# A change to a kernel

A Trainium2 kernel in Tile. Each change is traced through the code before it is run; then its result is given, and at the end why.

## The inputs

From the reference program:

~~~python
D_MODEL = 1024
BATCH = 1
SEQ = 512
DEPTH = 2
GRID_W = 64
CTX_LEN = 256
HEAD_DIM = 64
MIX_GROUP_WIDTH = D_MODEL // 2
ROPE_THETA = 10000.0
BLOCK_Q = 128
NORM_EPS = 1e-6
NEG_INF = -1e30
MLP_HIDDEN = 4 * D_MODEL
A_HEADS = MIX_GROUP_WIDTH // HEAD_DIM
A_KV_HEADS = A_HEADS // 4
B_HEADS = MIX_GROUP_WIDTH // HEAD_DIM
B_WIDTH = B_HEADS * HEAD_DIM
B_DECAY_LORA = 64
B_AAA_LORA = 64
B_GATE_LORA = 128
B_GN_EPS = 64e-5
B_IN = 3 * B_WIDTH + 2 * B_DECAY_LORA + 2 * B_AAA_LORA + B_GATE_LORA
C_HEADS = MIX_GROUP_WIDTH // HEAD_DIM
C_KV_HEADS = C_HEADS // 4
WINDOW = 128
D_HEAD_DIM = 64
D_HEADS = MIX_GROUP_WIDTH // D_HEAD_DIM
D_INNER = D_HEADS * D_HEAD_DIM
D_GROUPS = 2
D_STATE = 128
D_CONV = 5
D_XBC = D_INNER + 2 * D_GROUPS * D_STATE
CHUNK = 128
N_EVEN = (DEPTH + 1) // 2
N_ODD = DEPTH // 2
AB_SIZES = (A_HEADS * HEAD_DIM, A_KV_HEADS * HEAD_DIM, A_KV_HEADS * HEAD_DIM, B_IN)
AB_IN = sum(AB_SIZES)
CD_IN = sum(CD_SIZES)
F32 = jnp.float32
~~~

The reference program's inputs, by name, type and shape:

~~~text
x: float32 [1, 512, 1024]
c: float32 [1, 1024]
ctx: float32 [1, 256, 1024]
c_ctx: float32 [1024]
w_mod: float32 [2, 1024, 6144]
b_mod: float32 [2, 6144]
norm_mix: float32 [2, 1024]
norm_mlp: float32 [2, 1024]
w_out: float32 [2, 1024, 1024]
mlp_w1: float32 [2, 1024, 4096]
mlp_w2: float32 [2, 4096, 1024]
final_norm: float32 [1024]
ab_w_in: float32 [1, 1024, 2688]
a_q_norm: float32 [1, 64]
a_k_norm: float32 [1, 64]
b_mu_prev: float32 [1, 1920]
b_mu_next: float32 [1, 1920]
b_w0: float32 [1, 2, 512]
b_w2: float32 [1, 2, 64, 512]
b_a0: float32 [1, 2, 512]
b_a2: float32 [1, 2, 64, 512]
b_g2: float32 [1, 128, 512]
b_k_k: float32 [1, 512]
b_k_a: float32 [1, 512]
b_r_k: float32 [1, 8, 64]
b_ln_w: float32 [1, 512]
b_ln_b: float32 [1, 512]
cd_w_in: float32 [1, 1024, 2320]
c_sink: float32 [1, 8]
d_conv_w: float32 [1, 5, 1024]
d_conv_b: float32 [1, 1024]
d_dt_bias: float32 [1, 2, 8]
d_A_log: float32 [1, 2, 8]
d_D: float32 [1, 8]
d_norm_w: float32 [1, 512]
~~~

## The kernel

This version passes the check below. Parts that the changes do not touch are left out, as marked.

~~~python
import math
from contextlib import ExitStack
import numpy as np
import concourse.bass as bass
import concourse.tile as tile
from concourse import mybir
from concourse._compat import with_exitstack
F32 = mybir.dt.float32
F32R = mybir.dt.float32r
AF = mybir.ActivationFunctionType
ALU = mybir.AluOpType
AX = mybir.AxisListType
PSUM = bass.MemoryType.PSUM
DRAM = bass.MemoryType.DRAM
P = 128
D = 1024
KT = 8
NCTX = 256
NLAT = 512
NT = NCTX + NLAT
NTT = NT // P
# ... lines 22 to 25 left out
C = 32
NCH = NT // C
NB = NT // 64
WINDOW = 128
CTX_SEG = (0, NCTX, 1)
LAT_SEG = (NCTX, NLAT, 0)
HALVES = (slice(0, 64), slice(64, 128))
# ... lines 33 to 39 left out
class Cols:
    def __init__(self):
        self.at, self.parts, self.n = {}, [], 0
# ... lines 43 to 45 left out
        self.at[name] = (self.n, a.shape[1])
# ... lines 47 to 49 left out
        return np.ascontiguousarray(np.concatenate(self.parts, axis=1))
# ... lines 51 to 60 left out
    same = (p[:, None] // 64 == p[None, :] // 64).astype(f)
# ... lines 62 to 76 left out
    head, slot = p // 64, (p // 32) % 2
# ... lines 78 to 96 left out
def parameters(i):
# ... lines 98 to 103 left out
    c.add("kn", np.concatenate([i["a_k_norm"][0]] * 2))
    c.add("mup", feat(i["b_mu_prev"][0]))
    c.add("mun", feat(i["b_mu_next"][0]))
    c.add("w0", feat(i["b_w0"][0]))
    c.add("a0", feat(i["b_a0"][0]))
    c.add("kkw", feat(i["b_k_k"][0]))
    c.add("ka", feat(i["b_k_a"][0]))
    c.add("rk", feat(i["b_r_k"][0].reshape(-1)))
    c.add("lnw", feat(i["b_ln_w"][0]))
    c.add("lnb", feat(i["b_ln_b"][0]))
# ... lines 114 to 118 left out
    def rows(a):
        return np.broadcast_to(np.asarray(a).reshape(1, -1), (P, np.asarray(a).size))
    c.add("sink", rows(i["c_sink"][0]))
    c.add("dtb", rows(i["d_dt_bias"][0]))
    c.add("alog", rows(i["d_A_log"][0]))
    c.add("dskip", rows(i["d_D"][0]))
    return c
QPERM = np.concatenate([np.concatenate([np.arange(64) + 64 * h, np.arange(64) + 64 * (h + 4)]) for h in range(4)])
YPERM = np.arange(512).reshape(2, 2, 2, 64).transpose(0, 2, 1, 3).reshape(-1)
# ... lines 128 to 130 left out
def pack(i):
    i = {k: np.asarray(v) for k, v in i.items()}
# ... lines 133 to 137 left out
    o["lora"] = np.stack([i["b_w2"][0].reshape(P, 512), i["b_a2"][0].reshape(P, 512), i["b_g2"][0]])
# ... lines 139 to 146 left out
    o["win0"] = tiles_k(w[:, np.concatenate(cols)])
# ... lines 148 to 151 left out
    o["windt"] = np.ascontiguousarray(w[:, 2304:].reshape(KT, P, 16).transpose(1, 0, 2).reshape(P, KT * 16))
    rows = [np.concatenate([QPERM, 512 + n]) for n in (YPERM, np.arange(512))]
    o["wout"] = np.stack([tiles_k(i["w_out"][l][rows[l]]) for l in range(2)])
    o["w1"] = np.stack([tiles_k(i["mlp_w1"][l]) for l in range(2)])
# ... lines 156 to 162 stand in the diff
    V, A, G, T = nc.vector, nc.scalar, nc.gpsimd, nc.tensor
    def pool(name, bufs=1, space=bass.MemoryType.SB, stack=ctx, side="left"):
        waits = "pool" if space == DRAM else "tile"
        return stack.enter_context(tc.tile_pool(name=name, bufs=bufs, space=space, side=side, reuse_waits=waits))
    uid = [0]
    def u(s):
        uid[0] += 1
        return f"{s}_{uid[0]}"
# ... lines 171 to 177 left out
    def K(name, a=0, n=None):
        s, w = cc.at[name]
        return cst[:, s + a:s + (w if n is None else a + n)]
    def Q(name, a=0, n=None):
        s, w = pc.at[name]
        return par[:, s + a:s + (w if n is None else a + n)]
    ident, ones = K("ident"), K("ones")
    banks = {}
    def psum_pool(stack, side="left", **tags):
        for tag, v in tags.items():
            banks[tag] = v if isinstance(v, str) else (pool(u(f"ps_{tag}"), 1, PSUM, stack, side),) + v + (tag,)
    def psum(tag, name):
        if isinstance(banks[tag], str):
            tag = banks[tag]
        v = banks[tag]
        if isinstance(v, list):
            v.append(v.pop(0))
            v = v[0]
        p, bufs, n, tag = v
        return p.tile([P, 512 * n], F32, tag=tag, name=u(name), bufs=bufs)
    def split(hi, lo, src, lo_eng=None):
        A.activation(out=hi, in_=src, func=AF.Copy)
        (lo_eng or V).tensor_tensor(out=lo, in0=src, in1=hi.bitcast(F32), op=ALU.subtract)
    def weight(src, n=1024, pool=None):
        raw = wp.tile([P, 1024], F32, tag="wraw", name=u("wraw"), bufs=3)[:, 0:n]
        nc.sync.dma_start(raw, src)
        hi = (pool or wp).tile([P, 1024], F32R, tag="whi", name=u("whi"), bufs=3 if pool else 2)[:, 0:n]
# ... lines 205 to 212 stand in the diff
            for j, k in enumerate(ks):
                for ps, (wh, wl), w0 in items:
# ... lines 215 to 221 stand in the diff
        V.tensor_scalar(out=out, in0=tmp, scalar1=1.0, scalar2=0.5, op0=ALU.add, op1=ALU.mult)
    mhalf = cp.tile([P, 48], F32, name="mhalf")
    V.memset(mhalf, -0.5)
    def rsqrt(out, in_, scale, eps, n):
        V.tensor_scalar(out=out, in0=in_, scalar1=scale, scalar2=eps, op0=ALU.mult, op1=ALU.add)
        G.tensor_tensor(out=out, in0=out, in1=mhalf[:, 0:n], op=ALU.pow)
    modp = pool("mod")
    modT = modp.tile([P, 2, 48, 2], F32, name="modT")
    cs = modp.tile([P, KT, 32], F32, name="cs")
    V.memset(cs, 0.0)
    csg = modp.tile([P, KT * 2], F32, name="csg")
# ... lines 233 to 240 stand in the diff
                    wm = wp.tile([P, 1024], F32, tag="wraw", name=u("wmod"), bufs=3)
                    nc.sync.dma_start(wm, t["wmod"][3 * l + j - 1, k, n])
                for m in range(2):
                    r, c = 64 * n + 32 * m, slice(512 * m, 512 * m + 512)
                    if small is not None:
                        half = small.tile([P, 512], F32, tag="wm", name=u("wmod"), bufs=2)
                        nc.sync.dma_start(half, t["wmod"][3 * l + j - 1, k, n][:, c])
                    T.matmul(ps[r:r + 32, :], lhsT=cs[:, k, :], rhs=wm[:, c] if small is None else half,
                             start=k == 0, stop=k == KT - 1, tile_position=(0, r))
            yield
        if small is None:
            rows = wp.tile([P, 1024], F32, tag="wraw", name=u("mrows"), bufs=3)[:, 0:512]
# ... lines 253 to 259 stand in the diff
            out=modT[:, l, 16 * j:16 * j + 16, :].rearrange("p (n b) v -> p n b v", b=4),
            in0=pt.rearrange("p (b n r) -> p n b r", b=4, n=4)[:, :, :, 0:2],
            in1=Q("bmod", 48 * l + 16 * j, 16).rearrange("p (n b) -> p n b", b=4).unsqueeze(3).to_broadcast([P, 4, 4, 2]),
            op=ALU.add)
    def first_modulation(q, np_):
        ps = psum("mod", "mod")
        for kp in range(KT // 2):
            wm = np_.tile([P, 1024], F32, tag="wm", name=u("wmod"), bufs=6)
            nc.sync.dma_start(wm, t["wmod0"][q, kp])
            for j in range(2):
                k = 2 * kp + j
                for r in range(4):
                    T.matmul(ps[32 * r:32 * r + 32, 0:P], lhsT=cs[:, k, :], rhs=wm[:, 512 * j + P * r:512 * j + P * r + P],
                             start=k == 0, stop=k == KT - 1, tile_position=(0, 32 * r))
        rows = np_.tile([P, P], F32, tag="mrows", name=u("mrows"), bufs=2)
        V.tensor_copy(out=rows, in_=ps[:, 0:P])
        pt = psum("s", "modt")
        T.transpose(pt[:, 0:P], rows, ident)
        ks = slice(2 * q, 2 * q + 2)
        V.tensor_tensor(out=modT[:, 0, 0:16, :].rearrange("p (s k) v -> p s k v", s=2)[:, :, ks],
                        in0=pt[:, 0:P].rearrange("p (s k r) -> p s k r", s=2, k=2)[:, :, :, 0:2],
                        in1=Q("bmod", 0, 16).rearrange("p (s k) -> p s k", s=2)[:, :, ks].unsqueeze(3).to_broadcast([P, 2, 2, 2]),
                        op=ALU.add)
    def steps(*gens):
        for g in gens:
            for _ in g:
                yield
    def advance(gen):
        next(gen, None)
    def norm_scale(l, which, wname, a=None, k=0, n=KT):
        if a is None:
            a = modp.tile([P, KT, 2], F32, name=u("nscale"))
        V.scalar_tensor_tensor(out=a[:, k:k + n], in0=modT[:, l, 8 * which + k:8 * which + k + n, :], scalar=1.0,
                               in1=Q(wname, 8 * l + k, n).unsqueeze(2).to_broadcast([P, n, 2]),
                               op0=ALU.add, op1=ALU.mult)
        return a
    def mod(l, which, k, v):
        return modT[:, l, 8 * which + k, v:v + 1]
    onesr = cp.tile([P, P], F32R, name="onesr")
    V.tensor_copy(out=onesr, in_=ones)
    def add_squares(np_, acc, x, k, s, eng=G):
        ts = slice(s[0], s[0] + s[1])
        if k == 0:
            A.activation(out=acc[:, ts], in_=x[:, k, ts], func=AF.Square)
            return
        sq = np_.tile([P, NT], F32, tag="nsq", name=u("nsq"), bufs=2)
        A.activation(out=sq[:, ts], in_=x[:, k, ts], func=AF.Square)
        (V if k == KT - 1 else eng).tensor_tensor(out=acc[:, ts], in0=acc[:, ts], in1=sq[:, ts], op=ALU.add)
    def rms_rows(np_, acc, s, tag):
# ... lines 309 to 317 left out
        for j in (0, 1):
            V.tensor_tensor(out=dg[:, j, 0:n, :], in0=ident.unsqueeze(1).to_broadcast([P, n, P]),
                            in1=rr[j].bitcast(F32).unsqueeze(2).to_broadcast([P, n, P]), op=ALU.mult)
        bc = psum(tag, "nbc")[:, 0:n * P]
        for j in (0, 1):
            T.matmul(bc, lhsT=onesr, rhs=dg[:, j, 0:n, :], start=j == 0, stop=j == 1)
        return bc
    def norm_tile(np_, x, bc, a, l, shift, hh, hl, s, k, eng):
        ts = slice(s[0], s[0] + s[1])
        y = np_.tile([P, NT], F32, tag="ny", name=u("ny"), bufs=2)[:, ts]
        V.scalar_tensor_tensor(out=y, in0=x[:, k, ts], scalar=a[:, k, s[2]:s[2] + 1], in1=bc, op0=ALU.mult, op1=ALU.mult)
        A.activation(out=hh[:, k, ts], in_=y, func=AF.Identity, bias=mod(l, shift, k, s[2]))
        if eng is V:
            V.scalar_tensor_tensor(out=hl[:, k, ts], in0=y, scalar=mod(l, shift, k, s[2]),
                                   in1=hh[:, k, ts].bitcast(F32), op0=ALU.add, op1=ALU.subtract)
        else:
            G.tensor_scalar(out=y, in0=y, scalar1=mod(l, shift, k, s[2]), scalar2=None, op0=ALU.add)
            G.tensor_tensor(out=hl[:, k, ts], in0=y, in1=hh[:, k, ts].bitcast(F32), op=ALU.subtract)
    def norm_mod(np_, x, acc, a, l, shift, hh, hl, s, tag):
# ... lines 337 to 343 stand in the diff
    arD = [dr.tile([NTT, P, 4, 256], F32, name=f"arD{d}") for d in (0, 1)]
    kbD = [dr.tile([NTT, P, 4, 256], F32, name=f"kbD{d}") for d in (0, 1)]
    vD = dr.tile([NT, 2, 4, 64], F32, name="vD")
    g1D = dr.tile([4, P, NT], F32, name="g1D")
    g2D = dr.tile([4, P, NT], F32, name="g2D")
    oD = dr.tile([KT, P, NT], F32, name="oD")
    ttD = dr.tile([3, P, 1024], F32, name="ttD")
    rwp = pool("rwkv", stack=s0)
# ... lines 352 to 358 stand in the diff
        muc = rwp.tile([P, 15], F32, name="muc")
        V.tensor_tensor(out=muc, in0=Q("mup"), in1=Q("mun"), op=ALU.add)
        V.tensor_scalar(out=muc, in0=muc, scalar1=-1.0, scalar2=1.0, op0=ALU.mult, op1=ALU.add)
        with ExitStack() as sx:
            xp = pool("x0", stack=sx)
            x0 = xp.tile([P, KT, NT], F32, name="x0")
            with tc.high_priority():
                for k in range(KT):
                    (nc.sync if k % 2 else nc.scalar).dma_start(x0[:, k, :], t["x"][:, k * NT:(k + 1) * NT])
                acc = xp.tile([P, NT], F32, name="acc0")
                for k in range(KT):
                    for s in SEGS:
                        add_squares(xp, acc, x0, k, s, V)
                rb = xp.tile([P, NT], F32, name="rb")
                for s, tag in zip(SEGS, ("s", "l")):
                    A.activation(out=rb[:, s[0]:s[0] + s[1]], in_=rms_rows(xp, acc, s, tag), func=AF.Copy)
            a0 = modp.tile([P, KT, 2], F32, name="nscale")
            items = []
            for q in range(4):
                with tc.high_priority():
                    first_modulation(q, xp)
                    norm_scale(0, 1, "nmix", a0, 2 * q, 2)
                    for k in (2 * q, 2 * q + 1):
# ... lines 382 to 388 stand in the diff
                    nc.sync.dma_start(cst[:, 256:cc.n], t["const"][:, 256:cc.n])
            lead = [i[0] for i in items]
        ap = pool("a", stack=sa)
        aq = pool("a_last", stack=sa)
        lor = ap.tile([P, 3, 512], F32, name="lor")
        nc.scalar.dma_start(lor, t["lora"].rearrange("a p n -> p a n"))
        LORA = {"w2": lor[:, 0], "a2": lor[:, 1], "g2": lor[:, 2]}
        scan = ap.tile([P, 256], F32, name="scan")
        G.memset(scan, 1.0)
        G.memset(scan[:, ::C], 0.0)
        wah = ap.tile([P, 2, 8], F32, name="wah")
        for n, nm in enumerate(("w0", "a0")):
            V.tensor_scalar(out=wah[:, n], in0=Q(nm), scalar1=0.5, scalar2=None, op0=ALU.mult)
# ... lines 402 to 440 stand in the diff
        with tc.high_priority():
            wd = shifted(0, "wd", 1, lead[0], True)
        with tc.high_priority():
            ad = shifted(1, "ad", 1, lead[1])
            gd = shifted(2, "gd", 1, lead[2])
        A.activation(out=wd, in_=wd, func=AF.Tanh)
# ... lines 447 to 457 stand in the diff
        def load_k(p):
            k = shifted(3 + 3 * p, "fk", 2)
            sq = temp("sq")
            A.activation(out=sq, in_=k, func=AF.Square, scale=Q("kkw", p, 1))
            kps = psum("s", "kksum")
            token_sums(kps, 0, sq)
            kr = aq.tile([P, 12], F32, tag="kr", name=u("kr"), bufs=2)
# ... lines 465 to 490 stand in the diff
            V.tensor_tensor(out=a, in0=a, in1=kk, op=ALU.mult)
            kd.append(kd_)
            for n in range(0, NT, 256):
                V.tensor_tensor_scan(sg[:, n:n + 256], scan, sg[:, n:n + 256], 0.0, ALU.mult, ALU.add)
            e = ap.tile([P, NCH, C + 1], F32, tag="e", name=u("e"), bufs=2)
            ei = ap.tile([P, NCH, C + 1], F32, tag="ei", name=u("ei"), bufs=1)
            G.memset(e[:, :, 0:1], 1.0)
            G.memset(ei[:, :, 0:1], 1.0)
            A.activation(out=e[:, :, 1:C + 1], in_=ch(sg), func=AF.Exp, scale=-DECAY)
            A.activation(out=ei[:, :, 1:C + 1], in_=ch(sg), func=AF.Exp, scale=DECAY)
            A.activation(out=DD[d][:, p, :], in_=e[:, :, C], func=AF.Copy)
            ar = ap.tile([P, NCH, 2, C], F32, tag="ar", name=u("ar"), bufs=2)
            kb = ap.tile([P, NCH, 2, C], F32, tag="kb", name=u("kb"), bufs=2)
            inc, exc = slice(1, C + 1), slice(0, C)
# ... lines 505 to 509 left out
            V.tensor_tensor(out=ar[:, :, 1, :], in0=ch(kk), in1=fa_, op=ALU.mult)
            G.tensor_tensor(out=kb[:, :, d, :], in0=ch(kd_), in1=fb_, op=ALU.mult)
            V.tensor_tensor(out=kb[:, :, 1 - d, :], in0=ch(a), in1=fb_, op=ALU.mult)
            nc.sync.dma_start(arD[d][:, :, p, :].rearrange("i q c -> q i c"),
                                ar.rearrange("q (i c) s t -> q i (c s t)", i=NTT))
            nc.sync.dma_start(kbD[d][:, :, p, :].rearrange("i q c -> q i c"),
                                kb.rearrange("q (i c) s t -> q i (c s t)", i=NTT))
            mats.append((d, ar, kb))
        def tail(p, kd):
            r, v = rs_[p], vs[p]
            V.tensor_tensor(out=kd[0], in0=kd[0], in1=kd[1], op=ALU.add)
# ... lines 521 to 541 stand in the diff
            G.memset(n, 0.0)
            G.memset(n.rearrange("p a b -> p (a b)")[:, ::33], 1.0)
            tmp = aq.tile([P, 256], F32, tag="it", name=u("it"), bufs=1)
# ... lines 545 to 584 stand in the diff
            rsqrt(rr, sums[:, 0:12], 1.0 / 64, EPS, 12)
            lat = dst[:, NCTX:NT]
            pr = psum("l", "rot")[:, 0:512]
            T.matmul(pr, lhsT=K("perm"), rhs=lat, start=True, stop=True)
            rs = temp("rs")[:, 0:NLAT]
            V.tensor_tensor(out=rs, in0=pr, in1=K("sin"), op=ALU.mult)
            V.tensor_tensor(out=lat, in0=lat, in1=K("cos"), op=ALU.mult)
# ... lines 592 to 614 stand in the diff
        for p in range(4):
            kd, mats = [], []
            body(p, 0, kd, mats)
            if p < 3:
                load_k(p + 1)
            body(p, 1, kd, mats)
# ... lines 621 to 623 left out
            tail(p, kd)
            if p < 3:
                load_v(p + 1)
            for f in fillers[p]:
                f()
        for _ in mods:
            pass
    with ExitStack() as sb:
        psum_pool(sb, sc=(1, 2), pt=(2, 1), po=(1, 1), ch=(1, 1), zy=(2, 1))
        tp = pool("attention", stack=sb, side="right")
# ... lines 634 to 637 left out
        vtok = tp.tile([P, NTT, P], F32, name="vtok")
        nc.sync.dma_start(vtok, vaD)
        for g in (0, 1):
            kraw = wp.tile([P, 1024], F32R, tag="whi", name=u("kraw"), bufs=2)[:, 0:NT].bitcast(F32)
# ... lines 642 to 651 left out
        for n in range(3):
            G.memset(kbd[n], 0.0)
            V.tensor_tensor(out=ari[n].rearrange("p a c n -> p (a c) n")[:, :, 64:128], in0=ident[:, 0:64].unsqueeze(1).to_broadcast([P, 8, 64]),
                            in1=ident[:, 64:128].unsqueeze(1).to_broadcast([P, 8, 64]), op=ALU.add)
# ... lines 656 to 669 left out
        yacc = bp.tile([P, NTT, 2, 4, 64], F32, name="yacc")
        seen = set()
        turn = [0]
        def prepare(b):
# ... lines 674 to 693 left out
            def run():
                zks = {}
                for d in (0, 1):
# ... lines 697 to 703 left out
                    for m in (0, 1):
# ... lines 705 to 709 left out
                        pv = ps.rearrange("p (n x) -> p n x", x=P)
# ... lines 711 to 779 left out
        def outputs(state, win, j, vu):
            blk, ars, zs, _ = win
# ... lines 782 to 789 left out
            for d in (0, 1):
                i, c1, c = blk[d] // 2, blk[d] % 2, 1 - j if d else j
                dst = yacc[HALVES[c], i, c1].rearrange("p a e -> p (a e)")
                src = py[HALVES[d], 0:256]
# ... lines 794 to 806 left out
        def finish(tiles, ggs):
# ... lines 808 to 810 left out
            for j, i in enumerate(tiles):
# ... lines 812 to 815 left out
                sq = bp.tile([P, 8, 64], F32, tag="ysq", name=u("ysq"), bufs=1)
# ... lines 817 to 822 left out
            for j, i in enumerate(tiles):
# ... lines 824 to 826 left out
                pt = psum("zy", "yt")
# ... lines 828 to 839 left out
        def attend(qi, keys):
            kt0, kt1 = keys
            c0, c1 = 256 + P * kt0, 256 + P * kt1
            po = psum("po", "po")
            qr = wp.tile([P, 1024], F32R, tag="whi", name=u("qr"), bufs=2).bitcast(F32).rearrange("p (g j c) -> p g j c", g=2, j=4)
            for g in (0, 1):
                for o in HALVES:
                    nc.sync.dma_start(qr[o, g], qD[0:4, HALVES[g], P * qi:P * qi + P].rearrange("j q c -> q j c"))
            qs = wp.tile([P, 1024], F32R, tag="wlo", name=u("qs"), bufs=2).rearrange("p (g j c) -> p g j c", g=2, j=4)
            A.activation(out=qs, in_=qr, func=AF.Copy)
            V.tensor_tensor(out=qs[64:128], in0=qr[64:128], in1=qs[64:128].bitcast(F32), op=ALU.subtract)
            for g in (0, 1):
                r = HALVES[g]
                prob = []
                for j in range(4):
                    ps = psum("sc", "sc")
                    for s in SEGS:
                        if s[0] >= P * kt1:
                            continue
                        for m, kx in enumerate((kh, kl)):
                            T.matmul(ps[:, cols2(s)], lhsT=qs[:, g, j, :], rhs=kx[:, g, s[0]:s[0] + s[1]], start=m == 0, stop=m == 1)
                    st = tp.tile([P, 4], F32, tag="st", name=u("st"), bufs=6)
                    V.tensor_reduce(out=st[:, 0:1], in_=ps[:, c0:c1], op=ALU.max, axis=AX.X)
                    sc = sq8[:, qi, 2 * j + g:2 * j + g + 1]
                    V.tensor_scalar(out=st[:, 1:2], in0=st[:, 0:1], scalar1=sc, scalar2=-1.0, op0=ALU.mult, op1=ALU.mult)
                    pr = tp.tile([P, NT], F32, tag="prob", name=u("prob"), bufs=5)
                    pv = pr[:, 0:c1 - c0]
                    A.activation(out=pv, in_=ps[:, c0:c1], func=AF.Exp, scale=sc, bias=st[:, 1:2], accum_out=st[:, 2:3])
                    V.reciprocal(out=st[:, 3:4], in_=st[:, 2:3])
                    V.tensor_scalar(out=pv, in0=pv, scalar1=st[:, 3:4], scalar2=None, op0=ALU.mult)
                    prob.append(pr)
                    yield
                for kt in range(kt0, kt1):
                    pt = psum("pt", "pt")
                    for j in range(4):
                        T.transpose(pt[:, P * j:P * j + P], prob[j][:, P * (kt - kt0):P * (kt - kt0) + P], ident)
                    pts = tp.tile([P, 512], F32, tag="pts", name=u("pts"), bufs=2)
                    if kt % 2:
                        V.tensor_copy(out=pts, in_=pt)
                    else:
                        A.activation(out=pts, in_=pt, func=AF.Copy)
                    T.matmul(po[r, :], lhsT=vtok[:, kt, r], rhs=pts, start=kt == kt0, stop=kt == kt1 - 1, tile_position=(0, 64 * g))
                    yield
            o = tp.tile([P, 4, P], F32, tag="oa", name=u("oa"), bufs=1)
            A.activation(out=o.rearrange("p a c -> p (a c)"), in_=po, func=AF.Copy)
            nc.scalar.dma_start(oD[0:4, :, P * qi:P * qi + P].rearrange("a q c -> q a c"), o)
        def state_mixing(fill):
            state = None
            done = iter(())
            win, todo = prepare(0)
            for _ in todo:
                pass
            for b in range(NB):
                cur = win
# ... lines 894 to 896 left out
                if b < NB - 1:
                    win, todo = prepare(b + 1)
                for j in (0, 1):
                    with tc.high_priority():
                        vu, new = step(state, 2 * b + j, cur, j)
                    advance(fill)
                    outputs(state, cur, j, vu)
                    advance(fill)
                    state = new
                    for _ in range(3):
                        advance(todo)
                        advance(fill)
                    advance(done)
                if tiles:
# ... lines 911 to 917 stand in the diff
        for _ in attention:
            pass
    s0.close()
    xlp = pool("xlat", side="right")
    xl = xlp.tile([P, KT, NLAT], F32, name="xl")
    xc = xlp.tile([P, KT, NCTX], F32, name="xc")
# ... lines 924 to 927 left out
    class Stream:
        def __getitem__(self, ix):
            p, k, ts = ix
            if ts.start < NCTX:
                assert ts.stop <= NCTX
                return xc[p, k, ts]
            return xl[p, k, slice(ts.start - NCTX, ts.stop - NCTX)]
    x = Stream()
    class Latent:
        def __init__(self, t):
            self.t = t
        def __getitem__(self, ix):
            p, k, ts = ix
            return self.t[p, k, slice(ts.start - NCTX, ts.stop - NCTX)]
    def update(l, which, x, ps, m, segs):
        for s in segs:
            xs = x[:, m, s[0]:s[0] + s[1]]
            V.scalar_tensor_tensor(out=xs, in0=ps[:, cols2(s)], scalar=mod(l, which, m, s[2]), in1=xs, op0=ALU.mult, op1=ALU.add)
    def output_projection(l, x, half, pair, segs, then=None):
        for m in range(KT):
            w = weight(t["wout"][l, m][:, 512 * half:512 * half + 512], 512)
# ... lines 949 to 953 left out
    def load_o(mp, pair, half, segs):
        for s in segs:
            ts = slice(s[0], s[0] + s[1])
            for k in range(4):
                o = mp.tile([P, NT], F32, tag="relu", name=u("oload"), bufs=2)[:, 0:s[1]]
                nc.sync.dma_start(o, oD[4 * half + k][:, ts])
                split(pair[0][:, k, ts], pair[1][:, k, ts], o)
    def mlp(mp, md, l, x, segs, hh, hl, parts, square, then, side=iter(())):
        t0, t1 = segs[0][0], segs[-1][0] + segs[-1][1]
        ts = slice(t0, t1)
        for g in range(MLPG):
            dh, dl = dpair(md, g)
            for js in ((0, 1), (2,), (3,)) if g == 0 else ((0,), (1,), (2,), (3,)):
                items = []
                for j in js:
                    items.append((psum("w", "m1"), weight(t["w1"][l, 4 * g + j]), 0))
                    advance(side)
                product(items, hh, hl, range(KT), [(s,) for s in parts] if len(js) > 1 else (segs,))
                for j, it in zip(js, items):
                    r = mp.tile([P, NT], F32, tag="relu", name=u("relu"), bufs=2)
                    A.activation(out=r[:, ts], in_=it[0][:, 256 + t0:256 + t1], func=AF.Relu)
                    A.activation(out=r[:, ts], in_=r[:, ts], func=AF.Square)
                    split(dh[:, j, ts], dl[:, j, ts], r[:, ts])
            last = g == MLPG - 1
            for part in [(s,) for s in parts] if last else (segs,):
# ... lines 979 to 992 left out
    with ExitStack() as sc:
        psum_pool(sc, w=(3, 2), s=(1, 1), mod=(1, 1))
# ... lines 995 to 1002 left out
        scale = norm_scale(0, 4, "nmlp")
# ... lines 1004 to 1010 left out
        mods = steps(*(modulation(1, j) for j in range(3)))
# ... lines 1012 to 1025 left out
    with ExitStack() as sh:
        psum_pool(sh, w=(2, 2), l="pt", s="pt")
        sp = pool("l1", stack=sh)
        def temp(name):
            return sp.tile([P, NT], F32, tag="temp", name=u(name), bufs=3)
        def project(segs, *ns):
            items = [(psum("w", "win"), weight(t["win1"][n]), 0) for n in ns]
# ... lines 1033 to 1035 left out
        V.tensor_scalar(out=cw[:, 0:40], in0=Q("convw"), scalar1=0.5, scalar2=None, op0=ALU.mult)
        V.tensor_scalar(out=cw[:, 40:48], in0=Q("convb"), scalar1=0.5, scalar2=None, op0=ALU.mult)
        def conv(n, segs, dst):
# ... lines 1039 to 1049 left out
            sg = temp("sig")
            A.activation(out=sg[:, t0:t1], in_=f[:, t0:t1], func=AF.Tanh)
            V.scalar_tensor_tensor(out=dst, in0=sg[:, t0:t1], scalar=1.0, in1=f[:, t0:t1], op0=ALU.add, op1=ALU.mult)
        def to_tokens(src, dst, tag="l"):
# ... lines 1054 to 1063 left out
        def rotary1(dst, ps):
            raw = temp("rraw")
# ... lines 1066 to 1072 left out
        pk, pv = project(SEGS, 8, 9)
        kf1 = temp("kf1")
        A.activation(out=kf1[:, 0:NCTX], in_=pk[:, 256:512], func=AF.Copy)
# ... lines 1076 to 1082 left out
        A.activation(out=vr, in_=pv[:, 256:1024], func=AF.Copy)
# ... lines 1084 to 1096 left out
        ps = psum("w", "dt")
# ... lines 1098 to 1103 left out
        V.tensor_copy(out=dr_[0:16], in_=ps[0:16, 256:1024])
        pt = psum("s", "dtT")
# ... lines 1106 to 1108 left out
        def small(name):
# ... lines 1110 to 1113 left out
        V.tensor_tensor(out=dt, in0=pt[:, 0:96].rearrange("p (i c) -> p i c", c=16), in1=rows6("dtb"), op=ALU.add)
        A.activation(out=w1, in_=dt, func=AF.Abs)
        A.activation(out=w1, in_=w1, func=AF.Exp, scale=-1.0)
        V.tensor_scalar(out=w2_, in0=w1, scalar1=2.0, scalar2=None, op0=ALU.add)
        V.reciprocal(out=w2_, in_=w2_)
        V.tensor_tensor(out=w1, in0=w1, in1=w2_, op=ALU.mult)
        V.tensor_tensor(out=w2_, in0=w1, in1=w1, op=ALU.mult)
        V.tensor_scalar(out=w3, in0=w2_, scalar1=2.0 / 17, scalar2=None, op0=ALU.mult)
        for n in (15, 13, 11, 9, 7, 5, 3):
            V.scalar_tensor_tensor(out=w3, in0=w3, scalar=2.0 / n, in1=w2_, op0=ALU.add, op1=ALU.mult)
        V.scalar_tensor_tensor(out=w3, in0=w3, scalar=2.0, in1=w1, op0=ALU.add, op1=ALU.mult)
        V.scalar_tensor_tensor(out=dt, in0=dt, scalar=0.0, in1=w3, op0=ALU.max, op1=ALU.add)
        am = sp.tile([P, 16], F32, name="am")
        A.activation(out=am, in_=Q("alog"), func=AF.Exp)
        V.tensor_scalar(out=am, in0=am, scalar1=-1.0, scalar2=None, op0=ALU.mult)
        V.tensor_tensor(out=dta, in0=dt, in1=am.unsqueeze(1).to_broadcast(N6), op=ALU.mult)
        pt = psum("s", "acs")
# ... lines 1131 to 1137 left out
        V.tensor_scalar(out=nacs, in0=acs, scalar1=-1.0, scalar2=None, op0=ALU.mult)
        A.activation(out=eacs, in_=acs, func=AF.Exp)
        A.activation(out=cdec, in_=sums[:, 2], func=AF.Exp)
        V.tensor_tensor(out=wst, in0=sums[:, 2], in1=acs, op=ALU.subtract)
        A.activation(out=wst, in_=wst, func=AF.Exp)
        V.tensor_tensor(out=wst, in0=wst, in1=dt, op=ALU.mult)
        def attend1(qi):
# ... lines 1145 to 1147 left out
            po = psum("po", "po")
            for g in (0, 1):
                r = slice(64 * g, 64 * g + 64)
                prob = []
                for j in range(4):
# ... lines 1153 to 1168 left out
                    pv = pr[:, 0:256 + P * n]
# ... lines 1170 to 1176 left out
                for m, kt in enumerate(kts):
                    pt = psum("pt", "pt")
# ... lines 1179 to 1188 left out
            pv = po.rearrange("p (a c) -> p a c", c=P)
            A.activation(out=oh, in_=pv, func=AF.Copy)
            V.tensor_tensor(out=ol, in0=pv, in1=oh.bitcast(F32), op=ALU.subtract)
        attention = steps(*(attend1(qi) for qi in range(2, NTT)))
# ... lines 1193 to 1196 left out
        def project_z(half):
            ps = psum("w", "z")
            for n in (0, 1):
                wh, wl = weight(t["winz"][half, n])
                for i in range(4):
                    ts = slice(NCTX + P * i, NCTX + P * i + P)
# ... lines 1203 to 1228 left out
    with ExitStack() as si:
        hps.close()
        psum_pool(si, yd=(1, 1), ss=(2, 1), pt2=(1, 1))
# ... lines 1232 to 1259 left out
        def own(i):
            ts = slice(P * (i - 2), P * (i - 2) + P)
# ... lines 1262 to 1295 left out
        def rest(i):
            ts = slice(P * (i - 2), P * (i - 2) + P)
            y = ys[i]
            for d in (0, 1):
                po = psum("ss", "yo")
# ... lines 1301 to 1308 left out
            for g in (0, 1):
                sq = sp.tile([P, 256], F32, tag="gsq", name=u("gsq"), bufs=1)
# ... lines 1311 to 1315 left out
            pt = psum("ss", "yT")
# ... lines 1317 to 1329 left out
        todo, before = states(), iter(())
# ... lines 1331 to 1338 left out
        for _ in before:
            go(1)
        for _ in attention:
            pass
    with ExitStack() as so:
        psum_pool(so, w2=(1, 2))
# ... lines 1345 to 1347 left out
    with ExitStack() as se:
        psum_pool(se, s=(1, 1), mod=(1, 1), w=(3, 2))
# ... lines 1350 to 1355 left out
        scale = norm_scale(1, 4, "nmlp")
# ... lines 1357 to 1360 left out
        def to_out(s):
            ts = slice(s[0] - NCTX, s[0] - NCTX + s[1])
            bc = rms_rows(mp, acc, s, "s" if s[0] == NCTX else "mod")
# ... lines 1364 to 1384 left out
~~~

## The check

Each version is built for the chip and then run in the instruction-level simulator with its race detector on. The run must end, and the outputs must be finite and agree with the reference within bounds. A version can fail by a data race, a semaphore race, a deadlock, NaN or inf, wrong values, a read of memory that it has not written, or a refusal by the build. The simulator fills memory that was never written with NaN and refuses most reads of bytes that still belong to an earlier tile. Tile gives a tile its slot at its first write; tiles of one tag take their slots in the order in which the code first writes them, while other ready work may be reordered; a deadlock over slots is found when the kernel is built.

## Change 1, to the kernel above

~~~diff
--- before.py
+++ after.py
@@ -156,7 +156,11 @@
     w2 = i["mlp_w2"].reshape(2, MLPG, 4, P, 4, 2, P)
     o["w2"] = np.ascontiguousarray(w2.transpose(0, 1, 4, 3, 5, 2, 6).reshape(2, MLPG, 4, P, 1024))
     return o
-MODS = [0]*3+[1]*20
+INVS = 'GVV'
+FILL = '[[],[q_[3]],[q_[2]],[aqk,avv,q_[0],q_[1]]]'
+AMODS = [1,2]
+BMODS = []
+MODS = [1]*30
 @with_exitstack
 def tile_trunk(ctx: ExitStack, tc: tile.TileContext, t: dict, out, cc: Cols, pc: Cols):
     nc = tc.nc
@@ -205,8 +209,18 @@
         lo = (pool or wp).tile([P, 1024], F32R, tag="wlo", name=u("wlo"), bufs=3 if pool else 2)[:, 0:n]
         split(hi, lo, raw)
         return hi, lo
+    SEGS = (CTX_SEG, LAT_SEG)
     def cols2(seg):
         return slice(256 + seg[0], 256 + seg[0] + seg[1])
+    class Split:
+        def __init__(self, tag, name):
+            self.parts = {s[0]: psum(tag, name)[:, 0:s[1]] for s in SEGS}
+        def __call__(self, s):
+            return self.parts[s[0]]
+    def part(ps, s):
+        return ps(s) if isinstance(ps, Split) else ps[:, cols2(s)]
+    def tokens(s):
+        return slice(s[0], s[0] + s[1])
     def product(items, xh, xl, ks, segs, first=True, last=True, k0=0):
         n = len(ks)
         for sg in segs:
@@ -215,7 +229,7 @@
                     c = slice(w0 + 128 * (k0 + j), w0 + 128 * (k0 + j + 1))
                     for q, (a, b) in enumerate(((wh, xh), (wh, xl), (wl, xh))):
                         for s in sg:
-                            T.matmul(ps[:, cols2(s)], lhsT=a[:, c], rhs=b[:, k, s[0]:s[0] + s[1]],
+                            T.matmul(part(ps, s), lhsT=a[:, c], rhs=b[:, k, s[0]:s[0] + s[1]],
                                      start=first and j == 0 and q == 0, stop=last and j == n - 1 and q == 2)
     def sigmoid(out, in_, tmp, halfbias=None):
         A.activation(out=tmp, in_=in_, func=AF.Tanh, scale=0.5, **({} if halfbias is None else {"bias": halfbias}))
@@ -233,8 +247,8 @@
     sigmoid(csg, Q("cv"), csg)
     V.tensor_tensor(out=cs[:, :, 0:2], in0=Q("cv").rearrange("p (k v) -> p k v", v=2),
                     in1=csg.rearrange("p (k v) -> p k v", v=2), op=ALU.mult)
-    def modulation(l, j, small=None):
-        ps = psum("mod", "mod")
+    def modulation(l, j, small=None, tags=("mod", "s")):
+        ps = psum(tags[0], "mod")
         for k in range(KT):
             for n in range(2):
                 if small is None:
@@ -253,7 +267,7 @@
         else:
             rows = small.tile([P, 512], F32, tag="wm", name=u("mrows"), bufs=2)
         V.tensor_copy(out=rows, in_=ps)
-        pt = psum("s", "modt")
+        pt = psum(tags[1], "modt")
         for b in range(4):
             T.transpose(pt[:, 128 * b:128 * b + 128], rows[:, 128 * b:128 * b + 128], ident)
         V.tensor_tensor(
@@ -337,7 +351,6 @@
         bc = rms_rows(np_, acc, s, tag)
         for k in range(KT):
             norm_tile(np_, x, bc, a, l, shift, hh, hl, s, k, G if s[2] else V)
-    SEGS = (CTX_SEG, LAT_SEG)
     s0 = ctx.enter_context(ExitStack())
     qD = dr.tile([5, P, NT], F32, name="qD")
     vaD = dr.tile([P, NTT, P], F32, name="vaD")
@@ -352,7 +365,7 @@
     DD = [rwp.tile([P, 4, NCH], F32, name=f"DD{d}") for d in (0, 1)]
     sq8 = rwp.tile([P, NTT, 8], F32, name="sq8")
     with ExitStack() as sa:
-        psum_pool(sa, w=(2, 2), l=(1, 2), s=(1, 1), mod=(1, 1))
+        psum_pool(sa, w=(3, 1), l=(3, 1), s=(1, 1), mod=(1, 1))
         hp_ = pool("h", stack=sa, side="right")
         hh = hp_.tile([P, KT, NT], F32R, name="hh")
         hl = hp_.tile([P, KT, NT], F32R, name="hl")
@@ -382,7 +395,7 @@
                         for s in SEGS:
                             norm_tile(xp, x0, rb[:, s[0]:s[0] + s[1]], a0, 0, 0, hh, hl, s, k, V)
                 if q == 0:
-                    items = [(psum("l" if n == 2 else "w", "win"), weight(t["win0"][n], pool=xp), 0) for n in range(3)]
+                    items = [(Split("l" if n == 2 else "w", "win"), weight(t["win0"][n], pool=xp), 0) for n in range(3)]
                 for it in [items] if q < 3 else [[i] for i in items]:
                     product(it, hh, hl, range(2 * q, 2 * q + 2), [(s,) for s in SEGS], q == 0, q == 3, 2 * q)
                 if q == 2:
@@ -402,39 +415,40 @@
         kac = ap.tile([P, 4], F32, name="kac")
         V.tensor_scalar(out=kac, in0=Q("ka"), scalar1=-1.0, scalar2=1.0, op0=ALU.mult, op1=ALU.add)
         def project(*ns):
-            items = [(psum("w", "win"), weight(t["win0"][n]), 0) for n in ns]
+            items = [(Split("w", "win"), weight(t["win0"][n]), 0) for n in ns]
             product(items, hh, hl, range(KT), (SEGS,) if len(ns) == 1 else [(s,) for s in SEGS])
             for _ in ns:
-                for _ in range(MODS[n]):
+                for _ in range(MODS[ns[0]]):
                     advance(mods)
             return items[0][0] if len(ns) == 1 else [i[0] for i in items]
-        mods = steps(modulation(0, 1), modulation(0, 2))
+        mods = steps(*(modulation(0, j) for j in AMODS))
         def shifted(n, name, bufs=2, ps=None, copy=False):
             if ps is None:
                 ps = project(n)
-            src = ps[:, 256:1024]
-            if copy:
-                src = temp("raw")
-                A.activation(out=src, in_=ps[:, 256:1024], func=AF.Copy)
             i = F_INDEX[F_ORDER[n]]
             f = ap.tile([P, NT], F32, tag=name, name=u(name), bufs=bufs)
-            A.activation(out=f, in_=src, func=AF.Identity, scale=muc[:, i:i + 1])
             for s in SEGS:
-                a, b = s[0], s[0] + s[1]
-                V.scalar_tensor_tensor(out=f[:, a + 1:b], in0=src[:, a:b - 1], scalar=Q("mup", i, 1), in1=f[:, a + 1:b],
-                                       op0=ALU.mult, op1=ALU.add)
-                V.scalar_tensor_tensor(out=f[:, a:b - 1], in0=src[:, a + 1:b], scalar=Q("mun", i, 1), in1=f[:, a:b - 1],
-                                       op0=ALU.mult, op1=ALU.add)
+                ts, src = tokens(s), ps(s)
+                if copy:
+                    src = temp("raw")[:, ts]
+                    A.activation(out=src, in_=ps(s), func=AF.Copy)
+                y = f[:, ts]
+                A.activation(out=y, in_=src, func=AF.Identity, scale=muc[:, i:i + 1])
+                for o, r, m in ((slice(1, s[1]), slice(0, s[1] - 1), "mup"), (slice(0, s[1] - 1), slice(1, s[1]), "mun")):
+                    V.scalar_tensor_tensor(out=y[:, o], in0=src[:, r], scalar=Q(m, i, 1), in1=y[:, o], op0=ALU.mult, op1=ALU.add)
             return f
+        def tile_of(ps, i):
+            s = SEGS[i >= NCTX // P]
+            return ps(s)[:, P * i - s[0]:P * i - s[0] + P]
         def token_sums(ps, c, sq):
             for i in range(NTT):
                 T.matmul(ps[:, c + 2 * i:c + 2 * i + 2], lhsT=sq[:, P * i:P * i + P], rhs=K("blk2"), start=True, stop=True)
         def token_broadcast(r, name):
             e = temp("tbc").rearrange("p (i h e) -> p i h e", i=NTT, h=2)
             V.tensor_copy(out=e, in_=r.rearrange("p (i h) -> p i h", h=2).unsqueeze(3).to_broadcast([P, NTT, 2, 64]))
-            ps = psum("l", name)
+            ps = Split("l", name)
             for i in range(NTT):
-                T.matmul(ps[:, 256 + P * i:256 + P * i + P], lhsT=e[:, i, :, :].rearrange("p h e -> p (h e)"), rhs=ident, start=True, stop=True)
+                T.matmul(tile_of(ps, i), lhsT=e[:, i, :, :].rearrange("p h e -> p (h e)"), rhs=ident, start=True, stop=True)
             return ps
         def temp(name):
             return aq.tile([P, NT], F32, tag="temp", name=u(name), bufs=3)
@@ -447,11 +461,11 @@
         sigmoid(gd, gd, gd)
         abm = [None] * 3
         def lora(wname, d, p, src):
-            ps = psum("w" if p == 3 and wname == "w2" else "l", "lora")
+            ps = Split("l", "lora")
             r = slice(64 * d, 64 * d + 64)
             for s in SEGS:
-                T.matmul(ps[:, cols2(s)], lhsT=LORA[wname][r, P * p:P * p + P], rhs=src[r, s[0]:s[0] + s[1]], start=True, stop=True)
-            return ps[:, 256:1024]
+                T.matmul(ps(s), lhsT=LORA[wname][r, P * p:P * p + P], rhs=src[r, s[0]:s[0] + s[1]], start=True, stop=True)
+            return ps
         def ch(x):
             return x.rearrange("p (c t) -> p c t", t=C)
         ks, kks, rs_, vs = {}, {}, {}, {}
@@ -465,26 +479,34 @@
             rsqrt(kr, kps[:, 0:12], 1.0, 1e-12, 12)
             kk = ap.tile([P, NT], F32, tag="kk", name=u("kk"), bufs=2)
             bc = token_broadcast(kr, "kkbc")
-            V.scalar_tensor_tensor(out=kk, in0=k, scalar=Q("kkw", p, 1), in1=bc[:, 256:1024], op0=ALU.mult, op1=ALU.mult)
+            for s in SEGS:
+                ts = tokens(s)
+                V.scalar_tensor_tensor(out=kk[:, ts], in0=k[:, ts], scalar=Q("kkw", p, 1), in1=bc(s), op0=ALU.mult, op1=ALU.mult)
             ks[p], kks[p] = k, kk
         def load_r(p):
             rs_[p] = shifted(4 + 3 * p, "fr", 2)
         def load_v(p):
             v = vs[p] = shifted(5 + 3 * p, "fv", 2)
             vt = temp("vt").rearrange("p (i c) -> p i c", c=P)
-            pv = psum("l", "vt")
+            pv = Split("l", "vt")
             for i in range(NTT):
-                T.transpose(pv[:, 256 + P * i:256 + P * i + P], v[:, P * i:P * i + P], ident)
-            A.activation(out=vt.rearrange("p i c -> p (i c)"), in_=pv[:, 256:1024], func=AF.Copy)
+                T.transpose(tile_of(pv, i), v[:, P * i:P * i + P], ident)
+            for s in SEGS:
+                A.activation(out=vt.rearrange("p i c -> p (i c)")[:, tokens(s)], in_=pv(s), func=AF.Copy)
             for h in (0, 1):
                 nc.sync.dma_start(vD[:, h, p, :].rearrange("(i q) e -> q i e", q=P), vt[:, :, 64 * h:64 * h + 64])
         def body(p, d, kd, mats):
             k, kk, r = ks[p], kks[p], rs_[p]
             sg = ap.tile([P, NT], F32, tag="sg", name=u("sg"), bufs=2)
-            A.activation(out=sg, in_=lora("w2", d, p, wd), func=AF.Tanh, scale=0.5, bias=wah[:, 0, 4 * d + p:4 * d + p + 1])
+            ps = lora("w2", d, p, wd)
+            for s in SEGS:
+                A.activation(out=sg[:, tokens(s)], in_=ps(s), func=AF.Tanh, scale=0.5, bias=wah[:, 0, 4 * d + p:4 * d + p + 1])
             A.activation(out=sg, in_=sg, func=AF.Copy, scale=0.5, bias=0.5)
             a = ap.tile([P, NT], F32, tag="aa", name=u("aa"), bufs=2)
-            sigmoid(a, lora("a2", d, p, ad), a, wah[:, 1, 4 * d + p:4 * d + p + 1])
+            ps = lora("a2", d, p, ad)
+            for s in SEGS:
+                A.activation(out=a[:, tokens(s)], in_=ps(s), func=AF.Tanh, scale=0.5, bias=wah[:, 1, 4 * d + p:4 * d + p + 1])
+            V.tensor_scalar(out=a, in0=a, scalar1=1.0, scalar2=0.5, op0=ALU.add, op1=ALU.mult)
             kd_ = ap.tile([P, NT], F32, tag="kd", name=u("kd"), bufs=2)
             G.tensor_scalar(out=kd_, in0=a, scalar1=Q("ka", p, 1), scalar2=kac[:, p:p + 1], op0=ALU.mult, op1=ALU.add)
             G.tensor_tensor(out=kd_, in0=kd_, in1=k, op=ALU.mult)
@@ -521,21 +543,24 @@
             V.tensor_tensor(out=kd[0], in0=kd[0], in1=r, op=ALU.mult)
             rkb = ap.tile([P, P], F32, tag="rkb", name=u("rkb"), bufs=1)
             V.tensor_scalar(out=rkb, in0=K("blk"), scalar1=Q("rk", p, 1), scalar2=None, op0=ALU.mult)
-            pb = psum("l", "bonus")
+            pb = Split("l", "bonus")
             for s in SEGS:
-                T.matmul(pb[:, cols2(s)], lhsT=rkb, rhs=kd[0][:, s[0]:s[0] + s[1]], start=True, stop=True)
-            g2 = temp("g2")
-            V.tensor_tensor(out=g2, in0=v, in1=pb[:, 256:1024], op=ALU.mult)
-            pg = psum("l", "gate")
+                T.matmul(pb(s), lhsT=rkb, rhs=kd[0][:, tokens(s)], start=True, stop=True)
+            g1, g2 = temp("g1"), temp("g2")
             for s in SEGS:
-                T.matmul(pg[:, cols2(s)], lhsT=LORA["g2"][:, P * p:P * p + P], rhs=gd[:, s[0]:s[0] + s[1]], start=True, stop=True)
-            V.scalar_tensor_tensor(out=g2, in0=g2, scalar=Q("lnb", p, 1), in1=pg[:, 256:1024], op0=ALU.add, op1=ALU.mult)
-            g1 = temp("g1")
-            A.activation(out=g1, in_=pg[:, 256:1024], func=AF.Copy, scale=Q("lnw", p, 1))
+                V.tensor_tensor(out=g2[:, tokens(s)], in0=v[:, tokens(s)], in1=pb(s), op=ALU.mult)
+            pg = Split("l", "gate")
+            for s in SEGS:
+                T.matmul(pg(s), lhsT=LORA["g2"][:, P * p:P * p + P], rhs=gd[:, tokens(s)], start=True, stop=True)
+            for s in SEGS:
+                y = g2[:, tokens(s)]
+                V.scalar_tensor_tensor(out=y, in0=y, scalar=Q("lnb", p, 1), in1=pg(s), op0=ALU.add, op1=ALU.mult)
+                A.activation(out=g1[:, tokens(s)], in_=pg(s), func=AF.Copy, scale=Q("lnw", p, 1))
             for dst, g in ((g1D, g1), (g2D, g2)):
                 for h in (0, 1):
                     nc.sync.dma_start(dst[2 * (p // 2) + h, HALVES[p % 2]], g[HALVES[h]])
-        def inverse(g):
+        INV = [eval(q) for q in INVS]
+        def inverse(g, eng):
             m = aq.tile([P, 32, 32], F32, tag="im", name=u("im"), bufs=1)
             V.transpose(m.rearrange("p a b -> p (a b)"), abm[g])
             n = abm[g]
@@ -545,40 +570,44 @@
             for s in range(31):
                 rows, w = 31 - s, s + 1
                 tm = tmp[:, 0:rows * w].rearrange("p (a b) -> p a b", b=w)
-                V.tensor_tensor(out=tm, in0=m[:, s + 1:32, s:s + 1].to_broadcast([P, rows, w]),
+                eng.tensor_tensor(out=tm, in0=m[:, s + 1:32, s:s + 1].to_broadcast([P, rows, w]),
                                 in1=n[:, s:s + 1, 0:w].to_broadcast([P, rows, w]), op=ALU.mult)
-                V.tensor_tensor(out=n[:, s + 1:32, 0:w], in0=n[:, s + 1:32, 0:w], in1=tm, op=ALU.subtract)
+                eng.tensor_tensor(out=n[:, s + 1:32, 0:w], in0=n[:, s + 1:32, 0:w], in1=tm, op=ALU.subtract)
             V.transpose(m[0:64].rearrange("p a b -> p (a b)"), n[0:64].rearrange("p a b -> p (a b)"))
             V.transpose(m[64:128].rearrange("p a b -> p (a b)"), n[64:128].rearrange("p a b -> p b a"))
             nc.sync.dma_start(ttD[g], m.rearrange("p a b -> p (a b)"))
         def triangles(p, mats):
-            ps = psum("l", "ab")
-            psv = ps[:, 256:1024].rearrange("q (c y) -> q c y", y=C)
+            ps = Split("l", "ab")
+            psv = [ps(s).rearrange("q (c y) -> q c y", y=C) for s in SEGS]
+            n0 = NCTX // C
             for d, ar, kb in mats:
                 for c in range(NCH):
                     for h in (0, 1):
                         rows = slice(64 * h, 64 * h + 64)
                         q = 2 * d + h
                         l, r = (kb[rows, c, 1, :], ar[rows, c, 1, :]) if d == 0 else (ar[rows, c, 1, :], kb[rows, c, 0, :])
-                        T.matmul(psv[32 * q:32 * q + 32, c, :], lhsT=l, rhs=r, start=True, stop=True, tile_position=(64 * h, 32 * q))
+                        T.matmul(psv[c >= n0][32 * q:32 * q + 32, c - (n0 if c >= n0 else 0), :], lhsT=l, rhs=r,
+                                 start=True, stop=True, tile_position=(64 * h, 32 * q))
             c0 = 0
             while c0 < NCH:
                 g, at = divmod(NCH * p + c0, 32)
-                n = min(32 - at, NCH - c0)
+                n = min(32 - at, (n0 if c0 < n0 else NCH) - c0)
                 if at == 0:
                     abm[g] = aq.tile([P, 32, 32], F32, tag="abm", name=u("abm"), bufs=2)
-                V.tensor_tensor(out=abm[g][:, :, at:at + n], in0=psv[:, c0:c0 + n, :].rearrange("q c y -> q y c"),
+                b = c0 - (n0 if c0 >= n0 else 0)
+                V.tensor_tensor(out=abm[g][:, :, at:at + n], in0=psv[c0 >= n0][:, b:b + n, :].rearrange("q c y -> q y c"),
                                 in1=K("abmask").unsqueeze(2).to_broadcast([P, 32, n]), op=ALU.mult)
                 c0 += n
             for g in range(NCH * p // 32, NCH * (p + 1) // 32):
                 with tc.high_priority(-400 if g < 2 else None):
-                    inverse(g)
+                    inverse(g, INV[g])
         def attention_qk(n, nm, j):
             ps = project(n)
             dst = aq.tile([P, NT], F32, tag="qf", name=u("qf"), bufs=1)
-            A.activation(out=dst, in_=ps[:, 256:1024], func=AF.Copy, scale=Q(nm))
             sq = temp("sq")
-            A.activation(out=sq, in_=ps[:, 256:1024], func=AF.Square)
+            for s in SEGS:
+                A.activation(out=dst[:, tokens(s)], in_=ps(s), func=AF.Copy, scale=Q(nm))
+                A.activation(out=sq[:, tokens(s)], in_=ps(s), func=AF.Square)
             sums = psum("s", "qksum")
             token_sums(sums, 0, sq)
             rr = aq.tile([P, 12], F32, tag="kr", name=u("rr"), bufs=2)
@@ -592,23 +621,28 @@
             V.tensor_tensor(out=lat, in0=lat, in1=rs, op=ALU.add)
             if j is None:
                 bc = token_broadcast(rr, "kbc")
-                V.tensor_tensor(out=dst, in0=dst, in1=bc[:, 256:1024], op=ALU.mult)
+                for s in SEGS:
+                    V.tensor_tensor(out=dst[:, tokens(s)], in0=dst[:, tokens(s)], in1=bc(s), op=ALU.mult)
             else:
                 V.tensor_scalar(out=sq8[:, :, 2 * j:2 * j + 2], in0=rr.rearrange("p (i h) -> p i h", h=2), scalar1=0.125, scalar2=None, op0=ALU.mult)
             nc.scalar.dma_start(qD[4 if j is None else j], dst)
         def attention_v():
             ps = project(16)
             vraw = temp("vraw")
-            A.activation(out=vraw, in_=ps[:, 256:1024], func=AF.Copy)
-            pv = psum("l", "vtok")
+            for s in SEGS:
+                A.activation(out=vraw[:, tokens(s)], in_=ps(s), func=AF.Copy)
+            pv = Split("l", "vtok")
             for i in range(NTT):
-                T.transpose(pv[:, 256 + P * i:256 + P * i + P], vraw[:, P * i:P * i + P], ident)
+                T.transpose(tile_of(pv, i), vraw[:, P * i:P * i + P], ident)
             vt = temp("vtok")
-            A.activation(out=vt, in_=pv[:, 256:1024], func=AF.Copy)
+            for s in SEGS:
+                A.activation(out=vt[:, tokens(s)], in_=pv(s), func=AF.Copy)
             nc.scalar.dma_start(vaD.rearrange("p i c -> p (i c)"), vt)
         def attention_q(j):
             return lambda: attention_qk(17 + j, "qn", j)
-        fillers = [[], [attention_q(3)], [attention_q(2)], [lambda: attention_qk(15, "kn", None), attention_v, attention_q(0), attention_q(1)]]
+        aqk, avv = lambda: attention_qk(15, "kn", None), attention_v
+        q_ = [attention_q(j) for j in range(4)]
+        fillers = eval(FILL)
         load_k(0)
         load_r(0)
         load_v(0)
@@ -911,7 +945,10 @@
                     done = steps(done, finish(tiles, ggs))
             for _ in done:
                 pass
-        attention = steps(*(attend(qi, (0, 2) if qi < 2 else (0, NTT)) for qi in range(NTT)))
+        fill = [attend(qi, (0, 2) if qi < 2 else (0, NTT)) for qi in range(NTT)]
+        for at, j in BMODS:
+            fill.insert(at, modulation(0, j, tags=("po", "pt")))
+        attention = steps(*fill)
         for _ in range(40):
             advance(attention)
         state_mixing(attention)
~~~

### Trace

1. The diff, hunk by hunk.
- Constants `INVS='GVV'`, `FILL`, `AMODS`, `BMODS=[]`, `MODS=[1]*30`.
- `SEGS` moves up. New `Split` (one PSUM tile per segment), `part`, `tokens`.
- `product` writes `part(ps, s)`.
- `modulation` takes `tags`, with defaults equal to the old names.
- Phase A PSUM pool: `w=(3,1), l=(3,1), s=(1,1), mod=(1,1)`.
- `items`: three `Split`s, two on tag w and one on tag l.
- `project`, `shifted`, `tile_of`, `token_broadcast`, `lora`, `load_k`, `load_v`, `body`, `tail`: per-segment PSUM tiles.
- `inverse` takes an engine; group 0 runs on G.
- `triangles`: `psv` becomes two tiles, with new chunk indices.
- `attention_qk`, `attention_v`: per-segment reads. `fillers` comes from `eval(FILL)`.
- Phase B: a `fill` list, with nothing inserted.

2. Banks. `psum_pool` stores `(pool, bufs, n, tag)`, and `psum` returns `p.tile([P, 512 * n], ..., bufs=bufs)`. Before: w 2×2, l 1×2, s 1, mod 1, which is 8 banks. After: w 3×1, l 3×1, s 1, mod 1, again 8. The Trainium skill, page "PSUM — Partial Sum Buffer", gives 8 banks of 512 fp32 per partition. The context part is `[:, 0:256]` and the latent part is `[:, 0:512]`, so each matmul output stays inside one bank. The total fits.

3. How many w slots does the lead-in need? `[(Split("l" if n == 2 else "w", "win"), ...) for n in range(3)]` builds two `Split`s on w. Each calls `psum(tag, name)` once per segment, giving four w tiles: C0, L0, C1, L1. Tag l gets C2 and L2. Tag w has `bufs=3`. In the old code there were two w tiles of two banks each in two slots, which is the same four banks. Tag w now has three banks.

4. Order of first writes. At q=0 the loop `for it in [items] if q < 3` calls `product(items, hh, hl, range(0, 2), [(CTX,), (LAT,)], True, False, 0)`. The nest is `for sg in segs`, `for j, k in enumerate(ks)`, `for ps, ... in items`.
- sg=CTX, k=0: C0 takes w slot 0, C1 takes w slot 1, C2 takes an l slot. All three have `start` set.
- sg=CTX, k=1: the three tiles accumulate.
- sg=LAT, k=0: L0 takes w slot 2. L1 is the fourth w tile, and no slot is free.
L1's first matmul has to wait for the release of C0, C1 or L0.

5. When is one of them released? A release follows all accessors of the tile.
- C0 is written again at q=1 (k=2,3), q=2 (k=4,5) and q=3 (k=6,7, `stop`). Its one read is in `wd = shifted(0, "wd", 1, lead[0], True)`, where `A.activation(out=src, in_=ps(s), func=AF.Copy)` copies it.
- L0 is read in the same call.
- C1 is read in `shifted(1, "ad", ...)`.
All three releases lie behind the q=3 matmuls and behind code after `with ExitStack() as sx` closes.

6. Can the scheduler run C0's later matmuls ahead of the stalled L1? Other ready work may be reordered, so the TensorE order alone is no cycle. C0's matmuls for q=1..3 need only `hh`, `hl` from `norm_tile` and the weights. The weights take `whi` and `wlo` from `pool=xp` with `bufs=3`, three tiles in three slots. `first_modulation` uses tags mod and s, which L1 does not hold. C0 can therefore reach `stop` while L1 waits. The matter turns on what the readers of C0, L0 and C1 need.

7. What do the readers write? `shifted(0, ..., copy=True)` writes `src = temp("raw")[:, ts]` in pool `aq`, then `f = ap.tile(...)`. `shifted(1, ...)` reads C1 and writes `ad` in `ap`.
- `ap = pool("a", stack=sa)` and `aq = pool("a_last", stack=sa)` open on the left side straight after `xp` closes, so they take the addresses `xp` held.
- Per partition, `xp` holds x0 24576 B, acc0 3072, rb 3072, nsq 6144, wm 24576, mrows 1024, ny 6144, whi 12288, wlo 12288, plus the tiles of `rms_rows`, whose lines are left out. That is about 93 KB.
- L1's matmuls read the `whi` and `wlo` tiles of item 1, which live in `xp`. Those bytes are not released until L1 has run all 24 matmuls.

8. Is there a cycle? SBUF pools are opened with `reuse_waits="tile"`. By its name a new tile waits for the earlier tiles under its own bytes rather than for the whole pool. The placement of `temp`, `wd` and `ad` against `whi`/`wlo` cannot be read from the printed lines.
- If the first `temp` slot and `ad` both lie over item 1's weights, or if the allocator holds `ap` and `aq` until `xp` has drained, the chain closes: L1 waits for a w slot, each slot waits for a copy into `aq` or a write into `ap`, and that write waits for `xp` bytes that L1 still reads.
- `ap` holds lor 6144 B, wd, ad and gd at 3072 each, and fk, fr, fv, kk, sg, aa and kd at 6144 each. It also holds e 6336, ei 3168, ar 12288 and kb 12288, about 95 KB in all.
- `aq` thus starts near the end of `xp`'s range, where the weights could lie.
What the printed lines show for certain is four tiles in open accumulation on a three-slot tag, freed only by work in a later pool scope.

9. Remaining PSUM uses.
- `project(n)` with one `n` uses two w tiles of three. The next projection's latent tile waits for a read that depends only on the earlier projection.
- Tag l: each `Split` takes two of three slots, and its readers follow directly. In `attention_qk`, `pr = psum("l", "rot")[:, 0:512]` fits one bank, and `rs` reads it before `kbc` needs a second slot.
- `tile_of`: i=0,1 give context columns 0 and 128; i=2 gives 0; i=5 gives 384:512. All are in range.

10. `triangles`, with n0=8.
- p=0: c0=0, n=8, at=0, a new `abm[0]`; c0=8, n=16, b=0.
- p=1: at=24, n=8 fills group 0; c0=8 gives g=1, at=0, n=16.
- p=2: at=16, n=8; at=24, n=8, b=0; c0=16 gives g=2, at=0, n=8, b=8.
- p=3: at=8, n=8; at=16, n=16.
Every group is filled to 32, and b+n is at most 16.

11. `inverse` on G reads `m` and `n` and writes `tmp`, all SBUF tiles of `aq`, so GpSimd touches no PSUM. The Trainium skill, page "GPSIMD Engine Reference", warns that consecutive Pool instructions do not order the cores. Here each operand spans the same 128 partitions, and the broadcasts lie in free dims, so each core reads what it wrote itself.

12. Names. `eval(FILL)` and `eval(q)` run where `q_`, `aqk`, `avv`, `G` and `V` are referenced by the enclosing function. In `project`, `MODS[ns[0]]` has index at most 20 of 30. More `advance(mods)` calls only move modulation steps earlier. `temp` rotates three slots; `tail` holds g1 and g2 together, which is two.

13. Weighing. The rewritten indices check out, and the bank total is 8. The one fault found is at the start of phase A: the fourth w tile, L1, finds three slots held by open accumulations whose readers write into pools that reuse `xp`, while L1 reads weights in `xp`. The escape is byte placement that lets the readers of C0, L0 or C1 run early, which the printed lines do not show. The forecast is a slot deadlock found at build time.

Verdict before the run: it deadlocks (chance of passing: 27 in 100).

### Result

The version deadlocked.

~~~text
DeadlockException: Deadlock detected!
Tile win_48_285 (needed by I-321, InstMatmult from kernel.py::232) is waiting for a slot of tag 'w' of pool 'ps_w_1' (bufs=3); all of that tag's slots are held by win_42_276, win_43_277, win_47_284.
Tile whi_122_851 (needed by I-853, InstActivation from kernel.py::203) is waiting for a slot of tag 'whi' of pool 'weights' (bufs=2); all of that tag's slots are held by whi_114_780, whi_98_683.
Tile wmod_175_1260 (needed by I-1261, InstDMACopy from kernel.py::256) is waiting for a slot of tag 'wraw' of pool 'weights' (bufs=3); all of that tag's slots are held by wraw_121_849, wraw_143_971, wraw_172_1206.
If the tiles on a line above must be live at the same time, raise bufs= for their tag or give some of them another tag.
  line 1417, in kernel: with tile.TileContext(nc, schedule_with_timeline_sim=True) as tc:
~~~

## Trying a fix

Steps 3 to 5 found it: win_48_285 is L1; win_42_276, win_43_277 and win_47_284 are C0, L0 and C1, which fill `bufs=3` of tag w. The lead-in needs six open banks; w and l have six, so L1 takes l's spare slot.

~~~diff
--- before.py
+++ after.py
@@ -215,5 +215,5 @@
     class Split:
         def __init__(self, tag, name):
-            self.parts = {s[0]: psum(tag, name)[:, 0:s[1]] for s in SEGS}
+            self.parts = {s[0]: psum(g, name)[:, 0:s[1]] for g, s in zip((tag * 2)[:2], SEGS)}
         def __call__(self, s):
             return self.parts[s[0]]
@@ -396,5 +396,5 @@
                             norm_tile(xp, x0, rb[:, s[0]:s[0] + s[1]], a0, 0, 0, hh, hl, s, k, V)
                 if q == 0:
-                    items = [(Split("l" if n == 2 else "w", "win"), weight(t["win0"][n], pool=xp), 0) for n in range(3)]
+                    items = [(Split(("w", "wl", "l")[n], "win"), weight(t["win0"][n], pool=xp), 0) for n in range(3)]
                 for it in [items] if q < 3 else [[i] for i in items]:
                     product(it, hh, hl, range(2 * q, 2 * q + 2), [(s,) for s in SEGS], q == 0, q == 3, 2 * q)
~~~

C0, C1 and L0 fill w; C2, L1 and L2 fill l. The earlier norm tile on l is copied to `rb` before any product, so all six sums can finish and let `xp` drain. The bank total stays 8. The `whi` and `wmod` lines look like followers, since their projections queue behind L1 on tag w. A later slot cycle or a race in the GpSimd `inverse` could still have been hidden; that risk is smaller. Chance of passing: 84 in 100.

The patched version passed the check.

The passing run confirms that six open tiles over the six slots of w and l leave no slot deadlock, and that the `whi` and `wmod` waits needed no repair of their own. It does not test the new `inverse` engine or `triangles` alone, and it was not on a chip. The patch cures the fault and gives up no part of the change. `w=(4, 1), l=(2, 1)` is another place, not run.

## Why change 1 failed

The rule comes from the code and the message: tiles of one tag that are live together cannot outnumber its `bufs`. Before the change, items 0 and 1 each held one two-bank tile in the two slots of `w=(2, 2)`, and item 2 had tag l to itself. The message does not name the edge that keeps the holders' later work behind the waiting matmul; likely it is the `xp` bytes of steps 7 and 8.

On a chip. The build stops while the instructions are being ordered, so no program exists and nothing reaches a chip.

The trace in hindsight. Steps 3, 4 and 5 decided it and hold: four w tiles against `bufs=3`, L1 as the one left waiting, and holders freed only by work after q=3.

Steps 7 and 8 rested on a guess about byte placement, on the meaning of `reuse_waits="tile"`, and on left-out lines of `rms_rows`. The result settles that no escape let C0 be released early. It does not say which dependency closed the cycle, so the chain through the `xp` weights remains unconfirmed. The patched version leaves `xp`, `ap` and `aq` untouched and passes.

The trace named no second fault, and none showed. The patched version keeps the indices of steps 9 and 10 and `inverse` on G as the change wrote them, so its pass agrees with steps 9 to 11. Step 12 is wrong to speak of more `advance(mods)` calls. `MODS` grows only at indices 0 to 2, whose projections come from `lead`, and past index 22. The printed calls of `project` use indices 3 to 20, where the entry is 1 before and after.

To carry over. When one multi-bank PSUM tile is split into one tile per segment, count per tag the tiles whose accumulations are open at the same time and compare with that tag's `bufs`. An unchanged total of 8 banks does not show that each tag has enough slots.
